# A change to a kernel

A Trainium2 kernel in Tile. Each change is traced through the code before it is run; then its result is given, and at the end why.

## The inputs

From the reference program:

~~~python
D_MODEL = 1024
BATCH = 1
SEQ = 1024
DEPTH = 1
D_MIX = D_MODEL
POOL_WINDOWS = (2, 4, 8, 16)
POOL_GROUPS = len(POOL_WINDOWS)
POOL_CH = 64
POOL_WIDTH = POOL_GROUPS * POOL_CH
MAX_WIN = max(POOL_WINDOWS)
HGRN_WIDTH = D_MIX - POOL_WIDTH
HGRN_HEAD_DIM = 128
HGRN_HEADS = HGRN_WIDTH // HGRN_HEAD_DIM
CHUNK = 64
D_FF = 4 * D_MODEL
RMS_EPS = 1e-5
IN_WIDTH = POOL_WIDTH + 4 * HGRN_WIDTH
kernel_name = "hymba_pool_hgrn2_hybrid"
_drawn_inputs = setup_inputs
def setup_inputs(seed: int = 0) -> dict:
    key = jax.random.key(seed)
    ks = jax.random.split(key, 12)
    f32 = jnp.float32
    x = jax.random.normal(ks[0], (BATCH, SEQ, D_MODEL), f32)
    norm_mix_g = 1.0 + 0.05 * jax.random.normal(ks[1], (DEPTH, D_MODEL), f32)
    w_in = jax.random.normal(ks[2], (DEPTH, D_MODEL, IN_WIDTH), f32) * D_MODEL ** -0.5
    pool_w = jax.random.normal(ks[3], (DEPTH, POOL_GROUPS, POOL_CH, POOL_CH), f32) * POOL_CH ** -0.5
    pool_scale = 1.0 + 0.1 * jax.random.normal(ks[4], (DEPTH, POOL_WIDTH), f32)
    hgrn_lb_logits = 0.5 * jax.random.normal(ks[5], (DEPTH, HGRN_WIDTH), f32)
    hgrn_norm_g = 1.0 + 0.05 * jax.random.normal(ks[6], (DEPTH, HGRN_WIDTH), f32)
    w_out = jax.random.normal(ks[7], (DEPTH, D_MIX, D_MODEL), f32) * D_MIX ** -0.5
    norm_mlp_g = 1.0 + 0.05 * jax.random.normal(ks[8], (DEPTH, D_MODEL), f32)
    w_up = jax.random.normal(ks[9], (DEPTH, D_MODEL, D_FF), f32) * D_MODEL ** -0.5
    w_down = jax.random.normal(ks[10], (DEPTH, D_FF, D_MODEL), f32) * D_FF ** -0.5
    final_norm_g = 1.0 + 0.05 * jax.random.normal(ks[11], (D_MODEL,), f32)
    return {"x": x, "norm_mix_g": norm_mix_g, "w_in": w_in, "pool_w": pool_w,
            "pool_scale": pool_scale, "hgrn_lb_logits": hgrn_lb_logits,
            "hgrn_norm_g": hgrn_norm_g, "w_out": w_out, "norm_mlp_g": norm_mlp_g,
            "w_up": w_up, "w_down": w_down, "final_norm_g": final_norm_g}
def setup_inputs(seed=0):
    import zlib
    import numpy as np
    out = dict(_drawn_inputs(seed))
    spreads = {}
    factors = {}
    for name, (base, spread) in spreads.items():
        noise = np.random.default_rng([zlib.crc32(name.encode()), seed]).standard_normal(out[name].shape)
        drawn = base * np.exp(spread * noise) if base else spread * noise
        out[name] = __import__('jax').numpy.asarray(drawn.astype(out[name].dtype))
    for name, factor in factors.items():
        out[name] = (out[name] * factor).astype(out[name].dtype)
    return out
~~~

## The kernel

This version passes the check below.

~~~python
from contextlib import ExitStack
import numpy as np
import concourse.bass as bass
import concourse.tile as tile
from concourse import mybir
from concourse.masks import make_identity
from concourse._compat import with_exitstack
F32 = mybir.dt.float32
F32R = mybir.dt.float32r
BF16 = mybir.dt.bfloat16
U8 = mybir.dt.uint8
AF = mybir.ActivationFunctionType
ALU = mybir.AluOpType
P = 128
S = 1024
D = 1024
NT = S // P
KT = D // P
POOL_W = 256
HW = 768
NH = 6
D_FF = 4096
EPS = 1e-5
WINDOWS = (2, 4, 8, 16)
PAD = 16
MIXED_AT = 3
LAGS = {"start": 9, "near": (3, 0), "level": 4, "64": 2, "keys": 3, "updates": 2, "output": 4}
WARM_UP = 14
MIX_ORDER = (2, 3, 4, 5, 6, 0, 1, 7)
LEVELS = (1, 2, 4, 8, 16, 32)
FF_GROUP = 4
N_GROUPS = D_FF // (P * FF_GROUP)
def storage_tile(chunk):
    return chunk // 2 + chunk % 2 * (NT // 2)
def storage_rows():
    order = np.empty((NT, P), np.int64)
    for c in range(NT):
        chunk = np.arange(c * P, (c + 1) * P)
        order[storage_tile(c)] = chunk[::-1] if c % 2 else chunk
    return order.reshape(S)
@with_exitstack
def kernel_body(
    ctx: ExitStack,
    tc: tile.TileContext,
    x: bass.AP,
    x_t: bass.AP,
    norm_mix_g: bass.AP,
    w_in: bass.AP,
    pool_w: bass.AP,
    pool_scale: bass.AP,
    hgrn_lb_logits: bass.AP,
    hgrn_norm_g: bass.AP,
    w_out: bass.AP,
    norm_mlp_g: bass.AP,
    w_up: bass.AP,
    w_down: bass.AP,
    final_norm_g: bass.AP,
    masks_in: bass.AP,
    pool_const: bass.AP,
    out: bass.AP,
):
    nc = tc.nc
    pe, act, dve, pool = nc.tensor, nc.scalar, nc.vector, nc.gpsimd
    const = ctx.enter_context(tc.tile_pool(name="const", bufs=1))
    big = ctx.enter_context(tc.tile_pool(name="big", bufs=4))
    psd = ctx.enter_context(tc.tile_pool(name="psd", bufs=3, space=bass.MemoryType.PSUM))
    pss = ctx.enter_context(tc.tile_pool(name="pss", bufs=2, space=bass.MemoryType.PSUM))
    psm = ctx.enter_context(tc.tile_pool(name="psm", bufs=3, space=bass.MemoryType.PSUM))
    def dense_ps(name):
        return psd.tile([P, 512], F32, tag="dense", name=name)
    def score_ps(name):
        return pss.tile([P, 512], F32, tag="score", name=name)
    def misc_ps(name):
        return psm.tile([P, 512], F32, tag="misc", name=name)
    ident = const.tile([P, P], F32, name="ident")
    make_identity(nc, ident)
    dmask = const.tile([P, 32], U8, name="dmask")
    lmask = const.tile([P, len(LEVELS) * 2, NT // 2, 32], U8, name="lmask")
    ones = const.tile([P, 32], F32, name="ones")
    pconst = const.tile([P, 2, PAD + 1], F32, name="pconst")
    nhalf = const.tile([P, NT], F32, name="nhalf")
    pool.memset(nhalf, -0.5)
    junk = const.tile([P, 512], BF16, name="junk")
    g1 = const.tile([P, KT], F32, name="g1")
    pscale = const.tile([P, 2], F32, name="pscale")
    hg = const.tile([P, NH], F32, name="hg")
    lbl = const.tile([P, NH], F32, name="lbl")
    lb = const.tile([P, NH], F32, name="lb")
    om = const.tile([P, NH], F32, name="om")
    pw = const.tile([P, 2, P], F32, name="pw")
    def bcast_row(row, name):
        t = const.tile([P, D], F32, tag="gb", name=name)
        nc.sync.dma_start(t, row.partition_broadcast(P))
        return t
    def split(hi, lo, src):
        act.copy(hi, src)
        dve.tensor_tensor(out=lo, in0=src, in1=hi.bitcast(F32), op=ALU.subtract)
    def mm3(ps, lhs, rhs, start, stop):
        (lh, ll), (rh, rl) = lhs, rhs
        pe.matmul(ps, lh, rh, start=start, stop=False)
        pe.matmul(ps, lh, rl, start=False, stop=False)
        pe.matmul(ps, ll, rh, start=False, stop=stop)
    def rstd_of(ss, n, width, small, name):
        ms = small.tile([P, n], F32, tag="ms", name=f"ms_{name}")
        dve.tensor_scalar(ms, ss, 1.0 / width, EPS, op0=ALU.mult, op1=ALU.add)
        r = small.tile([P, n], F32, tag="rstd", name=f"rstd_{name}")
        pool.tensor_tensor(out=r, in0=ms, in1=nhalf[:, :n], op=ALU.pow)
        return r
    def transposed(src, hi, lo, col, name):
        for b in range(2):
            pt = misc_ps(f"pt_{name}_{b}")
            for j in range(4):
                pe.transpose(pt[:, j * P:(j + 1) * P], src[:, (4 * b + j) * P:(4 * b + j + 1) * P], ident)
            pv = pt.rearrange("p (j t) -> p j t", j=4)
            split(hi[:, 4 * b:4 * b + 4, col:col + P], lo[:, 4 * b:4 * b + 4, col:col + P], pv)
    def big_pair(name):
        return [
            tuple(big.tile([P, KT, 512], F32R, tag="big", name=f"{name}_{part}{h}") for part in ("hi", "lo"))
            for h in range(2)
        ]
    small = ctx.enter_context(tc.tile_pool(name="small", bufs=4))
    wring = {"raw": [], "split": [], "n": 0}
    wring["raw"] += [ctx.enter_context(tc.tile_pool(name="wraw", bufs=2))] * 2
    wring["split"] += [ctx.enter_context(tc.tile_pool(name="wsplit", bufs=4))] * 4
    def load_w(src, shape, name, queue=nc.sync):
        n = wring["n"]
        wring["n"] += 1
        raw = wring["raw"][n % len(wring["raw"])].tile([P, *shape], F32, tag="raw", name=f"raw_{name}")
        queue.dma_start(raw, src)
        pool_ = wring["split"][n % len(wring["split"])]
        hi = pool_.tile([P, *shape], F32R, tag="whi", name=f"whi_{name}")
        lo = pool_.tile([P, *shape], F32R, tag="wlo", name=f"wlo_{name}")
        split(hi, lo, raw)
        return hi, lo
    w_in_v = w_in[0].rearrange("(j p) c -> p j c", p=P)
    w_up_v = w_up[0].rearrange("(j p) c -> p j c", p=P)
    mixp = tc.alloc_tile_pool(name="mixp", bufs=NH, side="right")
    mix = [None] * KT
    with ExitStack() as pa:
        ha = pa.enter_context(tc.tile_pool(name="ha", bufs=2))
        HALF = S // 2
        V0 = POOL_W + 2 * HW
        def strided(t, offset, dims):
            ap = t[:, :] if len(t.shape) == 2 else t.rearrange("p a b -> p (a b)")
            return bass.AP(ap.tensor, ap.offset + offset, [ap.ap[0], *[list(d) for d in dims]])
        def queries(t, m):
            return strided(t, m, [(HALF - m, 2), (2 * m, HALF // (2 * m)), (1, m)])
        def keys(t, m):
            return strided(t, 0, [(HALF + m, 2), (2 * m, HALF // (2 * m)), (1, m)])
        def sibling(t, of_keys, m):
            n = HALF // m
            off, step = (1, n - 1) if of_keys else (0, n + 1)
            return strided(t, off, [(step, 2), (2, n // 2), (0, m)])
        def v_weights(pair):
            c0 = V0 + pair * 256
            return [load_w(w_in_v[:, 4 * b:4 * b + 4, c0:c0 + 256], [4, 256], f"v{pair}_{b}") for b in range(2)]
        warm = small.tile([P, 1], F32, tag="ss", name="warm")
        act.activation(warm, nhalf[:, :1], AF.Square)
        act.dma_start(g1, norm_mix_g)
        dve.memset(junk, 0.0)
        for i in range(WARM_UP):
            pe.matmul(score_ps(f"warm_{i}"), junk[:, :P], junk, start=True, stop=True)
        x_t_v = x_t.rearrange("(j p) t -> p j t", p=P)
        def load_xt(h, b, tag, bufs=2):
            t = ha.tile([P, 2, HALF], F32, tag=tag, name=f"xt_{h}_{b}", bufs=bufs)
            nc.sync.dma_start(t, x_t_v[:, 2 * b:2 * b + 2, h * HALF:(h + 1) * HALF])
            return t
        def load_rows(i):
            t = ha.tile([P, D], F32, tag=("T", "Kn")[i % 2], name=f"xn_{i}", bufs=1)
            nc.sync.dma_start(t, x[0, i * P:(i + 1) * P, :])
            return t
        scores = ha.tile([P, NT, P], F32, name="scores", tag="scores", bufs=1)
        hT = big_pair("hT")
        vts = {}
        pool.memset(pw, 0.0)
        pool.memset(scores, 0.0)
        rms_col = const.tile([P, NT], F32, name="rms_col")
        rms_row = const.tile([P, S], F32, tag="gb", name="rms_row")
        def split_xt(t, h, b):
            for e in range(2):
                j = 2 * b + e
                hi, lo = hT[h][0][:, j, :], hT[h][1][:, j, :]
                act.activation(hi, t[:, e, :], AF.Copy, scale=g1[:, j:j + 1])
                dve.scalar_tensor_tensor(
                    out=lo, in0=t[:, e, :], scalar=g1[:, j:j + 1], in1=hi.bitcast(F32), op0=ALU.mult, op1=ALU.subtract
                )
        def row_scales(h, tiles):
            ss = small.tile([P, 4], F32, tag="sso", name=f"ssx_{h}")
            for i, t in enumerate(tiles):
                squares = ha.tile([P, D], BF16, tag="pair", name=f"squares_{h}_{i}", bufs=3)
                act.activation(squares, t, AF.Square, accum_out=ss[:, i:i + 1])
            ms = small.tile([P, 4], F32, tag="ms", name=f"msx_{h}")
            dve.tensor_scalar(ms, ss, 1.0 / D, EPS, op0=ALU.mult, op1=ALU.add)
            r = rms_col[:, 4 * h:4 * h + 4]
            pool.tensor_tensor(out=r, in0=ms, in1=nhalf[:, :4], op=ALU.pow)
            rb = ha.tile([P, 4, P], F32, tag="pair", name=f"rb_{h}", bufs=3)
            dve.tensor_copy(rb, r[:, :, None].to_broadcast([P, 4, P]))
            pt = misc_ps(f"pt_rms_{h}")
            for i in range(4):
                pe.transpose(pt[:, i * P:(i + 1) * P], rb[:, i, :], ident)
            act.copy(rms_row[:, h * HALF:(h + 1) * HALF], pt)
        def finish(work):
            while True:
                try:
                    next(work)
                except StopIteration as end:
                    return end.value
        def dense_V(pair, ws, i):
            if i == 0:
                for hd in (2 * pair, 2 * pair + 1):
                    vts[hd] = ha.tile([P, NT, P], F32, tag="V", name=f"V_{hd}", bufs=3)
            ps = dense_ps(f"ps_v{pair}_{i}")
            for e in range(2):
                h, c = hT[(i + e) // 4], ((i + e) % 4) * P
                for j in range(KT):
                    w = ws[j // 4]
                    mm3(
                        ps[:, e * 256:(e + 1) * 256],
                        (h[0][:, j, c:c + P], h[1][:, j, c:c + P]),
                        (w[0][:, j % 4, :], w[1][:, j % 4, :]),
                        j == 0, j == KT - 1,
                    )
                    if j % 2:
                        yield
            return ps
        def scaled_V(pair, ps, i):
            for hd in range(2):
                for e in range(2):
                    act.activation(
                        vts[2 * pair + hd][:, i + e, :], ps[:, e * 256 + hd * P:e * 256 + (hd + 1) * P],
                        AF.Copy, scale=rms_col[:, i + e:i + e + 1],
                    )
        def col_tile(c0, name):
            return load_w(w_in_v[:, :, c0:c0 + P], [KT, P], name)
        def dense_T(dst, w, h, name):
            ps = dense_ps(f"ps_{name}_{h}")
            for j in range(KT):
                mm3(ps, (w[0][:, j, :], w[1][:, j, :]), (hT[h][0][:, j, :], hT[h][1][:, j, :]), j == 0, j == KT - 1)
                yield
            rv, pv = rms_row[:, h * HALF:(h + 1) * HALF], ps
            if len(dst.shape) == 3:
                rv, pv = rv.rearrange("p (c t) -> p c t", t=P), pv.rearrange("p (c t) -> p c t", t=P)
            dve.tensor_tensor(out=dst, in0=pv, in1=rv, op=ALU.mult)
            return ps
        def gated(t, w, h, name):
            sl = t[:, h * HALF:(h + 1) * HALF]
            ps = yield from dense_T(sl, w, h, name)
            act.activation(ps, sl, AF.Sigmoid)
            dve.tensor_tensor(out=sl, in0=ps, in1=sl, op=ALU.mult)
        def forget(f, k, w, h, hd):
            f, k = (t[:, h * HALF:(h + 1) * HALF] for t in (f, k))
            yield from dense_T(k, w, h, f"f{hd}")
            act.activation(f, k, AF.Sigmoid)
            act.activation(k, k, AF.Sigmoid, scale=-1.0)
            dve.tensor_scalar(k, k, om[:, hd:hd + 1], None, op0=ALU.mult)
            pool.tensor_scalar(f, f, om[:, hd:hd + 1], lb[:, hd:hd + 1], op0=ALU.mult, op1=ALU.add)
        def head_tiles(hd):
            return [ha.tile([P, S], F32, tag=tag, name=f"{tag}_{hd}") for tag in "QFK"]
        def gate_input(hd):
            return ha.tile([P, S], F32, tag="G", name=f"g_{hd}", bufs=1)
        def q_weights(hd):
            return col_tile(POOL_W + hd * P, f"q_{hd}")
        def f_weights(hd):
            return col_tile(POOL_W + HW + hd * P, f"f{hd}")
        xts, xns, w0 = {}, [], []
        for b, tag in enumerate("QQKK"):
            xts[0, b] = load_xt(0, b, tag)
            split_xt(xts[0, b], 0, b)
            if b < 2:
                c0 = V0
                w0.append(load_w(w_in_v[:, 4 * b:4 * b + 4, c0:c0 + 256], [4, 256], f"v0_{b}"))
        xns = [load_rows(i) for i in range(4)]
        wq = q_weights(0)
        for b, tag in enumerate("FFGS"):
            xts[1, b] = load_xt(1, b, tag, 2 if tag == "F" else 1)
            if b == 1:
                wf = f_weights(0)
            split_xt(xts[1, b], 1, b)
        xns += [load_rows(i) for i in range(4, NT)]
        pool.memset(ones, 1.0)
        mraw = ha.tile([P, len(LEVELS) * 2 + 1, 32], mybir.dt.int32, tag="Kn", name="mraw", bufs=1)
        nc.sync.dma_start(mraw, masks_in)
        nc.sync.dma_start(pconst, pool_const)
        nc.sync.dma_start(pscale, pool_scale)
        nc.sync.dma_start(hg, hgrn_norm_g)
        nc.sync.dma_start(lbl, hgrn_lb_logits)
        for k in range(2):
            for e in range(2):
                nc.sync.dma_start(pw[e * 64:(e + 1) * 64, k, e * 64:(e + 1) * 64], pool_w[0, 2 * k + e])
        for li in range(0, 2 * len(LEVELS), 2):
            act.copy(lmask[:, li:li + 2], mraw[:, li:li + 2, None, :].to_broadcast([P, 2, NT // 2, 32]))
        act.copy(dmask, mraw[:, 2 * len(LEVELS), :])
        mx = small.tile([P, NH], F32, tag="lbt", name="lb_shift")
        dve.tensor_tensor(out=mx, in0=lbl, in1=lbl, op=ALU.subtract)
        ex = small.tile([P, NH], F32, tag="lbt", name="lb_exp")
        act.activation(ex, mx, AF.Exp)
        rc = small.tile([P, NH], F32, tag="lbt", name="lb_rcp")
        dve.reciprocal(rc, ex)
        sm = small.tile([P, NH], F32, tag="lbt", name="lb_soft")
        dve.tensor_tensor(out=sm, in0=ex, in1=rc, op=ALU.mult)
        dve.tensor_tensor(out=lb, in0=sm, in1=sm, op=ALU.subtract)
        dve.tensor_scalar(om, lb, -1.0, 1.0, op0=ALU.mult, op1=ALU.add)
        q, f, k = head_tiles(0)
        for h in range(2):
            vps = [finish(dense_V(0, w0, i)) for i in (4 * h, 4 * h + 2)]
            row_scales(h, xns[4 * h:4 * h + 4])
            for e, ps in enumerate(vps):
                scaled_V(0, ps, 4 * h + 2 * e)
            finish(gated(q, wq, h, "q_0"))
            finish(forget(f, k, wf, h, 0))
        def column_sums(ps, terms, cols):
            for g in range(4):
                pe.matmul(ps[g * 32:(g + 1) * 32, cols], ones, terms[:, :, g, :], start=True, stop=True)
        def hgrn(hd, q, f, k, vt):
            sc = scores
            d0 = ha.tile([P, S], F32, tag="pair", name=f"d0_{hd}", bufs=3)
            dve.tensor_tensor(out=d0, in0=q, in1=k, op=ALU.mult)
            dve.tensor_tensor(out=q, in0=q, in1=f, op=ALU.mult)
            d1 = ha.tile([P, HALF], F32, tag="pair", name=f"d1_{hd}", bufs=3)
            dve.tensor_tensor(
                out=d1.rearrange("p (a n m) -> p a n m", a=2, m=1), in0=queries(q, 1), in1=keys(k, 1), op=ALU.mult
            )
            dec = ha.tile([P, S], F32, tag="T", name=f"dec_{hd}", bufs=1)
            t_m, off = deepen(q, k, f, dec, 0, 1)
            ps = score_ps(f"sc_{hd}_near")
            yield LAGS["near"][0]
            column_sums(ps, d0.rearrange("p (c g x) -> p c g x", g=4, x=32), slice(0, 256))
            yield LAGS["near"][1]
            column_sums(ps, d1.rearrange("p (c g x) -> p c g x", g=4, x=16), slice(256, 384))
            for g in range(4):
                pr = slice(g * 32, (g + 1) * 32)
                dve.copy_predicated(
                    sc[pr, :, pr], dmask[pr, None, :].to_broadcast([32, NT, 32]),
                    ps[pr, :256].rearrange("p (c x) -> p c x", x=32),
                )
                dve.copy_predicated(
                    strided(sc[pr], 1 + g * 32, [(HALF - 1, 2), (P, NT // 2), (2, 16)]),
                    lmask[pr, 0:2, :, g % 2 * 16:g % 2 * 16 + 16],
                    ps[pr, 256:384].rearrange("p (a c x) -> p a c x", a=2, x=16),
                )
            for li, m in enumerate(LEVELS[1:], 1):
                if m > 2:
                    t_m, off = deepen(q, k, t_m, dec, off, m // 2)
                kq = ha.tile([P, 2, HALF], F32, tag="pair", name=f"kq_{hd}_{m}", bufs=3)
                ks, qs = kq[:, 0, :], kq[:, 1, :].rearrange("p (a j x) -> p a j x", a=2, x=P // 2)
                act.copy(strided(ks, 0, [(m, 2), (2 * m, HALF // (2 * m)), (1, m)]), keys(k, m))
                act.copy(qs.rearrange("p a j (n m) -> p a (j n) m", m=m), queries(q, m))
                yield LAGS["level"]
                ps = score_ps(f"sc_{hd}_{m}")
                for c in range(NT // 2):
                    for g in range(2):
                        pe.matmul(
                            strided(ps[g * 64:(g + 1) * 64], c * 32, [(128, 2), (1, 32)]),
                            ks[:, c * P + g * 64:c * P + (g + 1) * 64], qs[:, :, c, g * 32:(g + 1) * 32],
                            start=True, stop=True,
                        )
                for g in range(2):
                    pr = slice(g * 64, (g + 1) * 64)
                    for a in range(2):
                        dve.copy_predicated(
                            strided(sc[pr], g * 64 + (a * HALF or m), [(P, NT // 2), (2 * m, 32 // m), (1, m)]),
                            lmask[pr, 2 * li + a, :, :].rearrange("p j (n m) -> p j n m", m=m),
                            ps[pr, a * P:(a + 1) * P].rearrange("p (j n m) -> p j n m", j=NT // 2, m=m),
                        )
            t_m, off = deepen(q, k, t_m, dec, off, 32)
            yield LAGS["64"]
            ps = score_ps(f"sc_{hd}_64")
            for i in (0, 4, 1, 5, 2, 6, 3, 7):
                a = i // 4 * 64
                pe.matmul(
                    ps[a:a + 64, i * 64:(i + 1) * 64], k[:, i * P + a:i * P + a + 64],
                    q[:, i * P + 64 - a:i * P + P - a], start=True, stop=True,
                )
            act.copy(sc[:64, :4, 64:], ps[:64, :256].rearrange("p (c t) -> p c t", c=4))
            act.copy(sc[64:, 4:, :64], ps[64:, 256:].rearrange("p (c t) -> p c t", c=4))
            t_m, off = deepen(q, k, t_m, dec, off, 64)
            kn = ha.tile([P, NT, P], F32, tag="Kn", name=f"kn_{hd}", bufs=1)
            st = ha.tile([P, NT, P], F32, tag="S", name=f"st_{hd}", bufs=1)
            yield LAGS["keys"]
            for b in range(2):
                pt = misc_ps(f"ptk_{hd}_{b}")
                for c in range(4 - b):
                    t0 = (4 * b + c) * P
                    pe.transpose(pt[:, c * P:(c + 1) * P], k[:, t0:t0 + P], ident)
                act.copy(kn[:, 4 * b:4 * b + 4 - b, :], pt[:, :(4 - b) * P].rearrange("p (c t) -> p c t", c=4 - b))
            yield LAGS["updates"]
            pus = []
            for b in range(2):
                pu = misc_ps(f"pu_{hd}_{b}")
                for c in range(4 - b):
                    i = 4 * b + c
                    pe.matmul(pu[:, c * P:(c + 1) * P], kn[:, i, :], vt[:, i, :], start=True, stop=True)
                pus.append(pu)
            for c in range(NT - 1):
                i, nxt = storage_tile(c), storage_tile(c + 1)
                u = pus[i // 4][:, (i % 4) * P:(i % 4 + 1) * P]
                if c == 0:
                    dve.tensor_copy(st[:, nxt, :], u)
                else:
                    dve.scalar_tensor_tensor(
                        out=st[:, nxt, :], in0=st[:, i, :], scalar=t_m[:, i:i + 1], in1=u, op0=ALU.mult, op1=ALU.add,
                    )
            yield LAGS["output"]
            on = ha.tile([P, NT, P], F32, tag="Kn", name=f"on_{hd}", bufs=1)
            for b in range(2):
                po = misc_ps(f"po_{hd}_{b}")
                for c in range(4):
                    i = 4 * b + c
                    pe.matmul(po[:, c * P:(c + 1) * P], sc[:, i, :], vt[:, i, :], start=True, stop=i == 0)
                    if i:
                        pe.matmul(po[:, c * P:(c + 1) * P], q[:, i * P:(i + 1) * P], st[:, i, :], start=False, stop=True)
                ss = small.tile([P, 4], F32, tag="sso", name=f"sso_{hd}_{b}")
                for c in range(4):
                    act.activation(junk[:, :P], po[:, c * P:(c + 1) * P], AF.Square, accum_out=ss[:, c:c + 1])
                r = rstd_of(ss, 4, P, small, f"o_{hd}_{b}")
                dve.tensor_tensor(
                    out=on[:, 4 * b:4 * b + 4, :], in0=po.rearrange("p (c t) -> p c t", c=4),
                    in1=r[:, :, None].to_broadcast([P, 4, P]), op=ALU.mult,
                )
            return on
        def deepen(q, k, t_m, dec, off, m):
            n = S // (2 * m)
            dve.tensor_tensor(out=queries(q, m), in0=queries(q, m), in1=sibling(t_m, False, m), op=ALU.mult)
            dve.tensor_tensor(out=keys(k, m), in0=keys(k, m), in1=sibling(t_m, True, m), op=ALU.mult)
            tv = t_m.rearrange("p (n two) -> p n two", two=2)
            nxt = dec[:, off:off + n]
            dve.tensor_tensor(out=nxt, in0=tv[:, :, 0], in1=tv[:, :, 1], op=ALU.mult)
            return nxt, off + n
        def mixed(hd, on, gate):
            t = mixp.tile([P, S], F32, tag="mix", name=f"mix_{2 + hd}")
            for b in range(2):
                pt = misc_ps(f"pto_{hd}_{b}")
                for c in range(4):
                    pe.transpose(pt[:, c * P:(c + 1) * P], on[:, 4 * b + c, :], ident)
                sl = slice(b * 512, (b + 1) * 512)
                dve.scalar_tensor_tensor(
                    out=t[:, sl], in0=pt, scalar=hg[:, hd:hd + 1], in1=gate[:, sl], op0=ALU.mult, op1=ALU.mult
                )
            mix[2 + hd] = t
        def by_chunk(ap, h):
            v = ap.rearrange("p (c two t) -> p c two t", two=2, t=P)[:, :, h, :]
            return v[:, :, ::-1] if h else v
        def pool_input(kt):
            u = ha.tile([P, S], F32, tag="GQ"[kt], name=f"u_{kt}", bufs=1 + kt)
            w = col_tile(kt * P, f"pool{kt}")
            for h in range(2):
                yield from dense_T(by_chunk(u, h), w, h, f"pool{kt}")
            wins = [ha.tile([P, S], F32, tag=tag, name=f"win{tag}_{kt}") for tag in "KF"]
            prev = u
            for lev in range(2 * kt + 2):
                sh = 1 << lev
                w = wins[lev % 2]
                dve.tensor_copy(w[:, :sh], prev[:, :sh])
                dve.tensor_tensor(out=w[:, sh:], in0=prev[:, sh:], in1=prev[:, :S - sh], op=ALU.add)
                prev = w
            for e in range(2):
                pr = slice(e * 64, (e + 1) * 64)
                w = wins[e]
                dve.tensor_tensor(out=w[pr, :PAD], in0=w[pr, :PAD], in1=pconst[pr, kt, :PAD], op=ALU.mult)
                dve.scalar_tensor_tensor(
                    out=u[pr, :], in0=w[pr, :], scalar=pconst[pr, kt, PAD:], in1=u[pr, :],
                    op0=ALU.mult, op1=ALU.subtract,
                )
            return u
        def pool_output(kt, u):
            t = ha.tile([P, S], F32, tag="V", name=f"mix_{kt}", bufs=3)
            for b in range(2):
                ps = misc_ps(f"psp_{kt}_{b}")
                pe.matmul(ps, pw[:, kt, :], u[:, b * 512:(b + 1) * 512], start=True, stop=True)
                for h in range(2):
                    c0 = h * 512 + b * 256
                    dve.tensor_scalar(
                        t[:, c0:c0 + 256].rearrange("p (c t) -> p c t", t=P), by_chunk(ps, h),
                        pscale[:, kt:kt + 1], None, op0=ALU.mult,
                    )
            mix[kt] = t
        def beside(hd):
            if hd + 1 < NH:
                heads[hd + 1] = q, f, k = head_tiles(hd + 1)
                wq = q_weights(hd + 1)
                for h in range(2):
                    yield from gated(q, wq, h, f"q_{hd + 1}")
                wf = f_weights(hd + 1)
                for h in range(2):
                    yield from forget(f, k, wf, h, hd + 1)
                if hd % 2 == 1:
                    pair = (hd + 1) // 2
                    vw = v_weights(pair)
                    for i in range(0, NT, 2):
                        ps = yield from dense_V(pair, vw, i)
                        scaled_V(pair, ps, i)
            else:
                u0 = yield from pool_input(0)
                u1 = yield from pool_input(1)
            gates[hd] = g = gate_input(hd)
            wg = col_tile(POOL_W + 3 * HW + hd * P, f"g_{hd}")
            for h in range(2):
                yield from gated(g, wg, h, f"g_{hd}")
                if hd + 1 == NH:
                    pool_output(h, (u0, u1)[h])
        heads, gates = {0: (q, f, k)}, {}
        with tc.manual_schedule(engines={mybir.EngineType.PE}):
            chain = hgrn(0, *heads[0], vts[0])
            lag = next(chain) + LAGS["start"]
            for hd in range(NH):
                work = beside(hd)
                step = 0
                while lag is not None:
                    for _ in range(lag):
                        next(work, None)
                    if step == MIXED_AT and hd:
                        mixed(hd - 1, on, gates[hd - 1])
                    step += 1
                    try:
                        lag = next(chain)
                    except StopIteration as end:
                        on, lag = end.value, None
                if hd + 1 < NH:
                    chain = hgrn(hd + 1, *heads[hd + 1], vts[hd + 1])
                    lag = next(chain)
                finish(work)
            mixed(NH - 1, on, gates[NH - 1])
        def row_block(src, r0, n, c0, name):
            return load_w(src[r0 * P:(r0 + n) * P, c0:c0 + 512].rearrange("(j p) c -> p j c", p=P), [n, 512], name)
        def out_weights(dh):
            blocks = [None] * (KT // 2)
            for j in MIX_ORDER[:-1:2]:
                blocks[j // 2] = row_block(w_out[0], j // 2 * 2, 2, dh * 512, f"wo_{dh}_{j // 2}")
            return blocks
        ws = out_weights(0)
        mT = big_pair("mT")
        for h in range(2):
            for j in MIX_ORDER:
                split(mT[h][0][:, j, :], mT[h][1][:, j, :], mix[j][:, h * 512:(h + 1) * 512])
    mixp.release()
    with ExitStack() as pb:
        xb = pb.enter_context(tc.tile_pool(name="xb", bufs=8, reuse_waits="tile"))
        wring["raw"].append(pb.enter_context(tc.tile_pool(name="wraw_b", bufs=1, reuse_waits="tile")))
        wring["split"] += [pb.enter_context(tc.tile_pool(name="wsplit_b", bufs=2, reuse_waits="tile"))] * 2
        hb = pb.enter_context(tc.tile_pool(name="hb", bufs=1, side="right", reuse_waits="tile"))
        xs = []
        for i in range(NT):
            t = xb.tile([P, D], F32, tag="x", name=f"x_{i}")
            nc.sync.dma_start(t, x[0, i * P:(i + 1) * P, :])
            xs.append(t)
        g2 = bcast_row(norm_mlp_g, "g2")
        sss = [small.tile([P, 2], F32, tag="ss2", name=f"ss2_{i}", bufs=8) for i in range(NT)]
        def rstd_of_parts(parts, name):
            for n, ss in enumerate(parts):
                t = small.tile([P, 1], F32, tag="part", name=f"ms{n}_{name}", bufs=8)
                if n == 0:
                    dve.tensor_scalar(t, ss, 1.0 / D, EPS, op0=ALU.mult, op1=ALU.add)
                else:
                    dve.scalar_tensor_tensor(out=t, in0=ss, scalar=1.0 / D, in1=ms, op0=ALU.mult, op1=ALU.add)
                ms = t
            r = small.tile([P, 1], F32, tag="rstd", name=f"rstd_{name}")
            pool.tensor_tensor(out=r, in0=ms, in1=nhalf[:, :1], op=ALU.pow)
            return r
        hns = []
        def mlp_input(i):
            transposed(hns[i], *h2T[i // 4], (i % 4) * P, f"h2_{i}")
        h2T = None
        for dh in range(2):
            if dh:
                ws = out_weights(dh)
            cs = slice(dh * 512, (dh + 1) * 512)
            pso = {}
            for i in range(NT):
                ahead = [i] if i > 1 else [0, 1] if i == 0 else []
                for e in ahead:
                    pso[e] = dense_ps(f"ps_o_{dh}_{e}")
                for n, j in enumerate(MIX_ORDER):
                    w = ws[j // 2]
                    for e in ahead:
                        m, c = mT[e // 4], (e % 4) * P
                        mm3(pso[e], (m[0][:, j, c:c + P], m[1][:, j, c:c + P]), (w[0][:, j % 2, :], w[1][:, j % 2, :]), n == 0, n == KT - 1)
                ps = pso[i]
                dve.tensor_tensor(out=xs[i][:, cs], in0=ps, in1=xs[i][:, cs], op=ALU.add)
                act.activation(junk, xs[i][:, cs], AF.Square, accum_out=sss[i][:, dh:dh + 1])
                if dh:
                    r = rstd_of_parts([sss[i][:, e:e + 1] for e in range(2)], f"n2_{i}")
                    hn = hb.tile([P, D], F32, tag="hid", name=f"hn_{i}", bufs=8)
                    dve.scalar_tensor_tensor(out=hn, in0=xs[i], scalar=r, in1=g2, op0=ALU.mult, op1=ALU.mult)
                    hns.append(hn)
                    if i == 4:
                        h2T = big_pair("h2T")
                    for n in {4: (0, 1), 5: (2,), 6: (3,)}.get(i, ()):
                        mlp_input(n)
        gf = bcast_row(final_norm_g[None, :], "gf")
        for g in range(N_GROUPS):
            hid = [
                tuple(hb.tile([P, S], F32R, tag="hid", name=f"hid{part}_{g}_{a}", bufs=8) for part in "hl")
                for a in range(FF_GROUP)
            ]
            wus = [load_w(w_up_v[:, :, (g * FF_GROUP + a) * P:(g * FF_GROUP + a + 1) * P], [KT, P], f"wu_{g}_{a}") for a in range(FF_GROUP)]
            order = [(a, h) for h in range(2) for a in range(FF_GROUP)] if g == 0 else [(a, h) for a in range(FF_GROUP) for h in range(2)]
            for a, h in order:
                ps = dense_ps(f"ps_u_{g}_{a}_{h}")
                w = wus[a]
                for j in range(KT):
                    mm3(ps, (w[0][:, j, :], w[1][:, j, :]), (h2T[h][0][:, j, :], h2T[h][1][:, j, :]), j == 0, j == KT - 1)
                r = hb.tile([P, 512], F32, tag="relu", name=f"relu_{g}_{a}_{h}", bufs=2)
                act.activation(r, ps, AF.Relu)
                sl = slice(h * 512, (h + 1) * 512)
                sq = hb.tile([P, 512], F32, tag="sq", name=f"sq_{g}_{a}_{h}", bufs=2)
                dve.tensor_tensor(out=sq, in0=ps, in1=r, op=ALU.mult)
                split(hid[a][0][:, sl], hid[a][1][:, sl], sq)
                if g == h == 0:
                    for n in ((4,), (5, 6), (7,), ())[a]:
                        mlp_input(n)
            wds = [
                [row_block(w_down[0], g * FF_GROUP + 2 * b, 2, dh * 512, f"wd_{g}_{dh}_{b}") for b in range(2)]
                for dh in range(2)
            ]
            last = g == N_GROUPS - 1
            pieces = [(i, c0, 512) for c0 in (0, 512) for i in range(NT)]
            if last:
                pieces = [(i, c0, n) for i in range(NT) for c0, n in ([(0, 512), (512, 512)] if i + 1 < NT else [(0, 512), (512, 256), (768, 256)])]
            for i, c0, n in pieces:
                cs = slice(c0, c0 + n)
                ps = dense_ps(f"ps_d_{g}_{c0}_{i}")[:, :n]
                c = slice(i * P, (i + 1) * P)
                for a in range(FF_GROUP):
                    w = wds[c0 // 512][a // 2]
                    wc = slice(c0 % 512, c0 % 512 + n)
                    mm3(ps, (hid[a][0][:, c], hid[a][1][:, c]), (w[0][:, a % 2, wc], w[1][:, a % 2, wc]), a == 0, a == FF_GROUP - 1)
                dve.tensor_tensor(out=xs[i][:, cs], in0=ps, in1=xs[i][:, cs], op=ALU.add)
                if not last:
                    continue
                if c0 == 0:
                    sss[i] = []
                    y = [hb.tile([P, 512], F32, tag=tag, name=f"y{tag}_{i}", bufs=2) for tag in ("relu", "sq")]
                ss = small.tile([P, 1], F32, tag="ss3", name=f"ss3_{i}_{c0}")
                act.activation(junk[:, :n], xs[i][:, cs], AF.Square, accum_out=ss)
                sss[i].append(ss)
                dve.tensor_tensor(out=y[c0 // 512][:, wc], in0=xs[i][:, cs], in1=gf[:, cs], op=ALU.mult)
                if c0 + n == D:
                    r = rstd_of_parts(sss[i], f"n3_{i}")
                    dve.tensor_scalar(y[0], y[0], r, None, op0=ALU.mult)
                    act.mul(y[1], y[1], r)
                    for oh in range(2):
                        (nc.sync, act)[oh].dma_start(out[0, i * P:(i + 1) * P, oh * 512:(oh + 1) * 512], y[oh])
_INS = [
    "x", "x_t", "norm_mix_g", "w_in", "pool_w", "pool_scale", "hgrn_lb_logits", "hgrn_norm_g",
    "w_out", "norm_mlp_g", "w_up", "w_down", "final_norm_g",
]
_BY_COLUMN = ["norm_mix_g", "pool_scale", "hgrn_lb_logits", "hgrn_norm_g"]
_OUTS = [((1, S, D), "float32")]
def _constants():
    s, col = np.arange(P)[:, None], np.arange(32)[None, :]
    masks = np.zeros((P, 2 * len(LEVELS) + 1, 32), np.int32)
    for li, m in enumerate(LEVELS):
        for odd in range(2):
            masks[:, 2 * li + odd, :] = s // m == 2 * ((s // 64 * 32 + col) // m) + odd
    masks[:, -1, :] = s % 32 == col
    pc = np.zeros((P, 2, PAD + 1), np.float32)
    for kt in range(2):
        for e in range(2):
            win = WINDOWS[2 * kt + e]
            pc[e * 64:(e + 1) * 64, kt, :PAD] = win / np.minimum(np.arange(PAD) + 1, win)
            pc[e * 64:(e + 1) * 64, kt, PAD] = 1.0 / win
    return {"masks": masks, "pool_const": pc}
def kernel(**inputs):
    import concourse.bacc as _bacc
    import concourse.tile as _tile
    from concourse import mybir as _mybir
    from concourse.bass_utils import run_bass_kernel_spmd as _run
    nc = _bacc.Bacc("TRN2", target_bir_lowering=False, num_devices=1)
    arrays, args = {}, []
    order = storage_rows()
    given = {n: np.ascontiguousarray(inputs[n]) for n in _INS if n != "x_t"}
    given["x"] = np.ascontiguousarray(given["x"][:, order])
    given["x_t"] = np.ascontiguousarray(given["x"][0].T)
    for n in _BY_COLUMN:
        given[n] = np.ascontiguousarray(given[n].reshape(-1, P).T)
    given = {n: given[n] for n in _INS}
    for name, a in {**given, **_constants()}.items():
        arrays[f"in_{name}_dram"] = a
        args.append(nc.dram_tensor(f"in_{name}_dram", a.shape, _mybir.dt.from_np(a.dtype), kind="ExternalInput").ap())
    for i, (shape, dtype) in enumerate(_OUTS):
        dt = _mybir.dt.from_np(np.dtype(dtype))
        args.append(nc.dram_tensor(f"out_{i}_dram", shape, dt, kind="ExternalOutput").ap())
    with _tile.TileContext(nc) as tc:
        kernel_body(tc, *args)
    r = _run(nc, [arrays], core_ids=[0])
    return np.ascontiguousarray(r.results[0]["out_0_dram"][:, np.argsort(order)])
~~~

## The check

Each version is built for the chip and then run in the instruction-level simulator with its race detector on. The run must end, and the outputs must be finite and agree with the reference within bounds. A version can fail by a data race, a semaphore race, a deadlock, NaN or inf, wrong values, a read of memory that it has not written, or a refusal by the build. The simulator fills memory that was never written with NaN and refuses most reads of bytes that still belong to an earlier tile. Tile gives a tile its slot at its first write; tiles of one tag take their slots in the order in which the code first writes them, while other ready work may be reordered; a deadlock over slots is found when the kernel is built.

## Change 1, to the kernel above

~~~diff
--- before.py
+++ after.py
@@ -25,7 +25,7 @@
 PAD = 16
 MIXED_AT = 3
 LAGS = {"start": 9, "near": (3, 0), "level": 4, "64": 2, "keys": 3, "updates": 2, "output": 4}
-WARM_UP = 14
+WARM_UP = 10
 MIX_ORDER = (2, 3, 4, 5, 6, 0, 1, 7)
 LEVELS = (1, 2, 4, 8, 16, 32)
 FF_GROUP = 4
@@ -122,14 +122,17 @@
     wring = {"raw": [], "split": [], "n": 0}
     wring["raw"] += [ctx.enter_context(tc.tile_pool(name="wraw", bufs=2))] * 2
     wring["split"] += [ctx.enter_context(tc.tile_pool(name="wsplit", bufs=4))] * 4
-    def load_w(src, shape, name, queue=nc.sync):
+    def w_tiles(shape, name):
         n = wring["n"]
         wring["n"] += 1
         raw = wring["raw"][n % len(wring["raw"])].tile([P, *shape], F32, tag="raw", name=f"raw_{name}")
-        queue.dma_start(raw, src)
         pool_ = wring["split"][n % len(wring["split"])]
         hi = pool_.tile([P, *shape], F32R, tag="whi", name=f"whi_{name}")
         lo = pool_.tile([P, *shape], F32R, tag="wlo", name=f"wlo_{name}")
+        return raw, hi, lo
+    def load_w(src, shape, name):
+        raw, hi, lo = w_tiles(shape, name)
+        nc.sync.dma_start(raw, src)
         split(hi, lo, raw)
         return hi, lo
     w_in_v = w_in[0].rearrange("(j p) c -> p j c", p=P)
@@ -163,7 +166,9 @@
         x_t_v = x_t.rearrange("(j p) t -> p j t", p=P)
         def load_xt(h, b, tag, bufs=2):
             t = ha.tile([P, 2, HALF], F32, tag=tag, name=f"xt_{h}_{b}", bufs=bufs)
-            nc.sync.dma_start(t, x_t_v[:, 2 * b:2 * b + 2, h * HALF:(h + 1) * HALF])
+            for e in range(2 if h == b == 0 else 1):
+                js = slice(e, e + 1) if h == b == 0 else slice(0, 2)
+                nc.sync.dma_start(t[:, js], x_t_v[:, 2 * b + js.start:2 * b + js.stop, h * HALF:(h + 1) * HALF])
             return t
         def load_rows(i):
             t = ha.tile([P, D], F32, tag=("T", "Kn")[i % 2], name=f"xn_{i}", bufs=1)
@@ -264,11 +269,14 @@
             return col_tile(POOL_W + HW + hd * P, f"f{hd}")
         xts, xns, w0 = {}, [], []
         for b, tag in enumerate("QQKK"):
+            if b % 2 == 0:
+                raw, hi, lo = w_tiles([4, 256], f"v0_{b // 2}")
+                w0.append((hi, lo))
+            js = slice(b % 2 * 2, b % 2 * 2 + 2)
+            nc.sync.dma_start(raw[:, js], w_in_v[:, 2 * b:2 * b + 2, V0:V0 + 256])
+            split(hi[:, js], lo[:, js], raw[:, js])
             xts[0, b] = load_xt(0, b, tag)
             split_xt(xts[0, b], 0, b)
-            if b < 2:
-                c0 = V0
-                w0.append(load_w(w_in_v[:, 4 * b:4 * b + 4, c0:c0 + 256], [4, 256], f"v0_{b}"))
         xns = [load_rows(i) for i in range(4)]
         wq = q_weights(0)
         for b, tag in enumerate("FFGS"):
~~~

### Trace

1. The diff, hunk by hunk.
- `WARM_UP = 10`: four fewer warm-up matmuls from `junk` into PSUM tag "score" (pool `pss`, 2 slots).
- `load_w` is divided: `w_tiles` advances `wring["n"]` and makes `raw`, `hi`, `lo`; `load_w` then issues the DMA and the split. The parameter `queue` goes away.
- `load_xt`: for h == b == 0 the single DMA becomes two, one per `t[:, js]` of width 1; all other calls keep one DMA with `js = slice(0, 2)`.
- First loading loop: the two `v0` loads become four half loads over b = 0..3, each followed by a split of its half; they are issued before the `load_xt` of the same b.

2. Warm-up. `for i in range(WARM_UP): pe.matmul(score_ps(f"warm_{i}"), junk[:, :P], junk, start=True, stop=True)` writes ten tiles alternating over two slots. Is any of them read, or does a later tile depend on the parity? Nothing reads a warm tile. The next score tile is `sc_0_near`; slots come from a free pool and Tile orders the reuse. Could the bits left by the warm-up matter? Every later score matmul carries `start=True`, which the Trainium skill's PSUM page gives as clearing the bits and overwriting. The near tile's first read is `ps[pr, :256]` and `ps[pr, 256:384]`, columns written by `column_sums` itself: 0..255 and 256..383. The 64-level tile reads `ps[:64, :256]`, written by i = 0..3 with a = 0, and `ps[64:, 256:]`, written by i = 4..7 with a = 64. No reader leans on warm data. `junk` is memset before its first read.

3. Names in `load_w`. Does any caller pass `queue`? The calls are in `v_weights`, `col_tile` and `row_block`; each gives `src, shape, name` only. In `load_w`, `raw, hi, lo = w_tiles(shape, name)`, then the DMA into `raw`, then `split`. `raw`, `hi` and `lo` in the loading loop are locals of the kernel function, and the functions that use those names bind their own: `transposed` has parameters `hi, lo`; `split_xt` assigns `hi, lo` inside. No closure reads the outer ones. `js` is local in `load_xt`, and the loop's `js` is separate.

A loop variable named `h` does not come into it: `load_xt` has its own `h`, and `split_xt(xts[0, b], 0, b)` passes 0.

4. Tile naming and tags. The default tag is overridden: `tag="raw"`, `"whi"`, `"wlo"`, so the move of the `tile()` calls into `w_tiles` cannot change a tag. Shape `[P, 4, 256]` F32 is 4096 bytes per partition, as `[KT, P]` and `[2, 512]` are. No pool grows.

5. Ring order. Formerly n = 0 and 1 were v0_0 and v0_1, then wq n = 2, wf n = 3. Now b = 0 calls `w_tiles` (n = 0), b = 2 calls it (n = 1), wq is n = 2, wf is n = 3. In phase A both ring lists hold one pool repeated, so the index does not matter. First-write order: raw v0_0 at b = 0, raw v0_1 at b = 2, then q_0, f0. The `raw` pool has 2 slots: q_0 takes v0_0's slot after both splits that read it, which are written at b = 0 and b = 1. The `hi`/`lo` pool has 4 slots: v0_0, v0_1, q_0, f0 fill them without waiting. The next one, in `beside`, follows the V matmuls.

6. Could the partial release bite: is a tile released before its second half is written? The release depends on all accessors, and the code traces both halves of v0_0 before any third raw tile. With 2 slots and v0_0, v0_1 live, q_0 waits on the act and dve readers of v0_0, which depend only on DMAs already issued. No cycle arises there.

7. The half loads, by hand. b = 0: `js = slice(0, 2)`, source `w_in_v[:, 0:2, 1792:2048]` (V0 = 256 + 1536 = 1792). b = 1: `b % 2 * 2` = 2, `js = slice(2, 4)`, source j = 2:4. b = 2: new tile, `js = 0:2`, source j = 4:6. b = 3: `js = 2:4`, source j = 6:8. The old loads were v0_0 = j 0:4 and v0_1 = j 4:8. `dense_V` reads `ws[j // 4]` at `j % 4`: j = 2 reads v0_0 index 2, loaded from j = 2; j = 6 reads v0_1 index 2, loaded from j = 6; j = 7 index 3. All eight agree, and all bytes of `hi` and `lo` get written before the first matmul that reads them, in `dense_V(0, w0, i)`. `w0` gets two tuples, appended at b = 0 and b = 2, each naming the same tiles that later halves fill.

8. The split's operands. `split(hi[:, js], lo[:, js], raw[:, js])`: `act.copy(hi, src)` writes F32R from F32; `dve.tensor_tensor(out=lo, in0=src, in1=hi.bitcast(F32), ...)`. Here `hi` is an AP slice, whereas in `load_w` it is a tile. Does `bitcast` exist on a slice? `split_xt` takes slices `hT[h][0][:, j, :]` and calls `hi.bitcast(F32)` on them; `transposed` and the mT split pass slices to `split`, which does the same. The two-index form `hi[:, js]` on a 3-D tile leaves `[P, 2, 256]`; the same indexing occurs in `lmask[:, li:li + 2]`. Both inputs begin at partition 0, so the quadrant condition on two SBUF inputs holds. DVE reads `hi` after ACT writes it, which Tile orders.

9. The x half loads. h == b == 0: range(2), e = 0 gives `js = slice(0, 1)`, source `x_t_v[:, 0:1, 0:512]`; e = 1 gives `slice(1, 2)`, source 1:2. Shapes `[P, 1, 512]` on both sides. Otherwise range(1), `slice(0, 2)`, source `2b:2b+2`. At h = 1, b = 0, `h == b == 0` is false, so one DMA. `split_xt` reads `t[:, 0, :]` and `t[:, 1, :]`; each half has its DMA. The conditional parses as `range(2 if ... else 1)`.

10. Queue order against slots. On the sync queue: v0_0a, x00, x00b, v0_0b, x01, v0_1a, x02, v0_1b, x03, then rows. Tags "Q" and "K" have two slots each, filled by b = 0..3; none waits. `load_rows` tags "T" and "Kn" with bufs 1: xn_2 waits for xn_0's reader, an `act.activation` in `row_scales`. That block sits behind `finish(dense_V...)` in code only; ACT's instructions ahead of it need DMAs issued after xn_2 (wq's split, F, G, S). Was this already so in the passing version, and does the diff alter it? Tile schedules by readiness, so squares may go ahead; the DMA sequence from `load_rows` on is unaltered, and the new instructions before it wait on nothing from after it. `squares_0_i` uses "pair", which has 3 slots and no dependence on the new loads.

11. Forecast. The riskiest new access is the half-tile DMA `raw[:, js]` with b = 1 and 3, which must fill the rest of a tile made one trip earlier; it closes on `js = slice(b % 2 * 2, b % 2 * 2 + 2)` against `ws[j // 4]` and `j % 4`. What remains open is scheduler order around single-slot tags, which the diff touches only lightly. The version is expected to pass.

Verdict before the run: it passes the check (chance of passing: 94 in 100).

### Result

The version passed the check.

## Why change 1 passed

A near version deadlocked:

~~~text
DeadlockException: Deadlock detected!
Tile whi_q_0_196 (needed by I-198, InstTensorCopy from kernel.py::96) is waiting for a slot of tag 'whi' of pool 'wsplit' (bufs=4); all of that tag's slots are held by whi_v0_0_139, whi_v0_1_152, whi_v0_2_164, whi_v0_3_176.
Tile raw_q_1_654 (needed by I-655, InstDMACopy from kernel.py::129) is waiting for a slot of tag 'raw' of pool 'wraw' (bufs=2); all of that tag's slots are held by raw_f0_208, raw_q_0_194.
Tile g2_3667 (needed by I-3668, InstDMACopy from kernel.py::93) is waiting for a slot of tag 'gb' of pool 'const' (bufs=1); all of that tag's slots are held by rms_row_136.
[cut]
~~~

From that version to this one:

~~~diff
--- before.py
+++ after.py
@@ -123,12 +123,15 @@
     wring["raw"] += [ctx.enter_context(tc.tile_pool(name="wraw", bufs=2))] * 2
     wring["split"] += [ctx.enter_context(tc.tile_pool(name="wsplit", bufs=4))] * 4
-    def load_w(src, shape, name, queue=nc.sync):
+    def w_tiles(shape, name):
         n = wring["n"]
         wring["n"] += 1
         raw = wring["raw"][n % len(wring["raw"])].tile([P, *shape], F32, tag="raw", name=f"raw_{name}")
-        queue.dma_start(raw, src)
         pool_ = wring["split"][n % len(wring["split"])]
         hi = pool_.tile([P, *shape], F32R, tag="whi", name=f"whi_{name}")
         lo = pool_.tile([P, *shape], F32R, tag="wlo", name=f"wlo_{name}")
+        return raw, hi, lo
+    def load_w(src, shape, name):
+        raw, hi, lo = w_tiles(shape, name)
+        nc.sync.dma_start(raw, src)
         split(hi, lo, raw)
         return hi, lo
@@ -216,10 +219,9 @@
                 h, c = hT[(i + e) // 4], ((i + e) % 4) * P
                 for j in range(KT):
-                    per = KT // len(ws)
-                    w = ws[j // per]
+                    w = ws[j // 4]
                     mm3(
                         ps[:, e * 256:(e + 1) * 256],
                         (h[0][:, j, c:c + P], h[1][:, j, c:c + P]),
-                        (w[0][:, j % per, :], w[1][:, j % per, :]),
+                        (w[0][:, j % 4, :], w[1][:, j % 4, :]),
                         j == 0, j == KT - 1,
                     )
@@ -268,5 +270,10 @@
         xts, xns, w0 = {}, [], []
         for b, tag in enumerate("QQKK"):
-            w0.append(load_w(w_in_v[:, 2 * b:2 * b + 2, V0:V0 + 256], [2, 256], f"v0_{b}"))
+            if b % 2 == 0:
+                raw, hi, lo = w_tiles([4, 256], f"v0_{b // 2}")
+                w0.append((hi, lo))
+            js = slice(b % 2 * 2, b % 2 * 2 + 2)
+            nc.sync.dma_start(raw[:, js], w_in_v[:, 2 * b:2 * b + 2, V0:V0 + 256])
+            split(hi[:, js], lo[:, js], raw[:, js])
             xts[0, b] = load_xt(0, b, tag)
             split_xt(xts[0, b], 0, b)
~~~

The weak place is tag "whi" of `wsplit`, `bufs=4`. The near version's loop called `load_w` for every b, so four v0 tiles filled it. The message has whi_q_0_196 waiting while whi_v0_0_139 to whi_v0_3_176 hold every slot.

Those tiles are last read by `dense_V(0, w0, i)` for i = 4 and 6, at h = 1. In code order `gated(q, wq, h, "q_0")` at h = 0 comes first and needs q_0's split weights. Its `ps_q_0_0` is written under tag "dense" before `ps_v0_4`, and tiles of one tag are first written in code order, so the later V matmuls cannot overtake it. The part of the message printed here does not show that PE half of the cycle; it follows from the code. raw_q_1_654 waits behind raw_q_0_194 and raw_f0_208, most likely because their splits are stalled; g2_3667 looks like a later consequence.

Here `if b % 2 == 0:` calls `w_tiles([4, 256], ...)` only at b = 0 and 2. v0_0, v0_1, q_0 and f0 make exactly four tiles, and the half loads fill `raw[:, js]` without a further slot. The deciding rule, slot count against tiles live until a later reader, comes from the code and the message. A build deadlock gives no program.

On a chip. No chip run of this version is shown, and a pass in the simulator leaves that open.

The trace in hindsight. The forecast was right. Step 5 decided it: "v0_0, v0_1, q_0, f0 fill them without waiting", with the next tile, q_1, after the V matmuls. That is the same count that the near version broke, with four v0 tiles before q_0. Step 7 closed the other risk, since j = 2 and j = 6 land at index 2 of their tiles. A sentence in step 3 is false: it lists the callers of `load_w` as `v_weights`, `col_tile` and `row_block`, but the list `wus` in the MLP loop also calls it directly; that call too gives only `src, shape, name`, so the conclusion stands. Step 11 named the half-tile DMA as the riskiest access, while the near run shows the slots of "whi" to be the tight resource; its open doubt, order around single-slot tags, is settled for this build by the pass. No step rested on left-out lines.

To carry over. When a weight load is cut into smaller DMAs, count the tiles of its tag that stay live until their last reader against `bufs`, including those that an earlier matmul in code order still needs; cutting the transfer inside one tile adds no slot.
